# A change to a kernel

A Trainium2 kernel in Tile. Each change is traced through the code before it is run; then its result is given, and at the end why.

## The inputs

From the reference program:

~~~python
D_MODEL = 1024
BATCH = 1
SEQ = 256
DEPTH = 2
D_CONV = D_MODEL
CONV_GROUPS = 8
SHORT_CONV_K = 3
D_RNN = D_MODEL
RNN_HEADS = 4
RNN_HEAD_DIM = D_RNN // RNN_HEADS
RNN_CONV_K = 4
LRU_C = 8.0
N_BRANCH = 2
D_FF = 2816
D_IN = 3 * D_CONV + 2 * D_RNN + N_BRANCH * D_MODEL
SPLITS = (D_CONV, 2 * D_CONV, 3 * D_CONV, 3 * D_CONV + D_RNN, 3 * D_CONV + 2 * D_RNN)
ALPHA = (2.0 * DEPTH) ** 0.25
BETA = (8.0 * DEPTH) ** -0.25
LN_EPS = 1e-5
DEPTH_2 = 1
CHUNK = 64
QBLK = 128
EPS = 1e-6
REC_HEADS = 4
REC_DK = 128
REC_DV = 128
REC_W = REC_HEADS * REC_DV
ATT_HEADS = 8
ATT_DH = 64
ATT_W = ATT_HEADS * ATT_DH
IDX_HEADS = 8
IDX_DIM = 64
TOPK_MAX = 256
NUM_BUCKETS = 32
MAX_DISTANCE = 128
N_GROUPS = 4
EXPERTS_PER_GROUP = 4
N_EXPERTS = N_GROUPS * EXPERTS_PER_GROUP
TOP_K_EXPERTS = 2
D_EXPERT = 512
MIX_W = REC_W + ATT_W
D_IN_2 = int(sum(IN_SIZES))
IN_OFFSETS = tuple(int(o) for o in np.cumsum(IN_SIZES)[:-1])
_drawn_inputs = setup_inputs
def setup_inputs(seed=0):
    out = dict(first_inputs(seed))
    for name, value in second_inputs(seed + 1).items():
        if name != "x":
            out[name + "_2"] = value
    return out
def setup_inputs(seed=0):
    import zlib
    import numpy as np
    out = dict(_drawn_inputs(seed))
    spreads = {}
    factors = {'b_merge': 2.964,
     'rg_b': 6.037,
     'norm1_g_2': 3.137,
     'norm2_g_2': 8.0,
     'lb_logits_2': 8.0,
     'rec_out_g_2': 8.0,
     'q_norm_g_2': 8.0,
     'k_norm_g_2': 8.0,
     'idx_k_norm_g_2': 3.952,
     'idx_k_norm_b_2': 4.735,
     'attn_out_g_2': 8.0,
     'b_rg_2': 8.0,
     'b_re_2': 42.444}
    for name, (base, spread) in spreads.items():
        noise = np.random.default_rng([zlib.crc32(name.encode()), seed]).standard_normal(out[name].shape)
        drawn = base * np.exp(spread * noise) if base else spread * noise
        out[name] = __import__('jax').numpy.asarray(drawn.astype(out[name].dtype))
    for name, factor in factors.items():
        out[name] = (out[name] * factor).astype(out[name].dtype)
    return out
~~~

## The kernel

This version passes the check below. Parts that the changes do not touch are left out, as marked.

~~~python
import math
from collections import deque
from contextlib import ExitStack
import concourse.bass as bass
import concourse.tile as tile
from concourse import mybir
from concourse._compat import with_exitstack
F32 = mybir.dt.float32
F32R = mybir.dt.float32r
I32 = mybir.dt.int32
U8 = mybir.dt.uint8
AF = mybir.ActivationFunctionType
ALU = mybir.AluOpType
AX = mybir.AxisListType
PSUM = bass.MemoryType.PSUM
D = 1024
S = 256
DEPTH = 2
DFF = 2816
NPAIR = DFF // 128
ALPHA = (2.0 * DEPTH) ** 0.25
LN_EPS = 1e-5
EPS = 1e-6
NRAW = 5
NSPLIT = 6
NSTAG = 5
OFF_B, OFF_C, OFF_V, OFF_XR, OFF_YR, OFF_G = 0, 1024, 2048, 3072, 4096, 5120
Z_RQ, Z_RF, Z_RI, Z_RG, Z_AQ, Z_AK, Z_AV, Z_IQ, Z_IK = 0, 512, 1024, 1536, 2048, 2560, 3072, 3584, 4096
ZSEQ = (Z_RF, Z_RQ, Z_IK, Z_IQ, Z_AK, Z_AV, Z_RI, Z_RG)
V_BM, V_SC, V_RC, V_RCB, V_RGB, V_AP, V_LAYER = 0, 16, 40, 72, 80, 96, 104
V_BADA = 2 * V_LAYER
V_N1 = V_BADA + 48
V_N2 = V_N1 + 8
V_C = V_N2 + 8
V_LB = V_C + 8
NV = V_LB + 8
ADA = 16
GATES = (1, 1)
NEG = -1.0e30
BUCKETS = (8, 12, 16, 23, 32, 46, 64, 91)
BIG = 99.0
R_QG, R_KG, R_IG, R_IB, R_AO, R_RO, R_BR, R_C, NROW = 0, 64, 128, 192, 256, 768, 1280, 1300, 2324
C_IOTA, C_LT, C_MASK, C_SCAN, C_W4, NCONST = 128, 256, 384, 1408, 1664, 1668
LEVELS = (1, 2, 4, 8, 16, 32, 64)
def ada_block(l, j, p):
    n = 2 * l + j
    return ADA * n + p - 6 if n < 3 and 6 <= p < 6 + ADA else None
def weight_order():
    order = []
    def ffn(l, j):
        order.extend(("e1", l, j, q) for q in range(4))
        for p in range(2, NPAIR):
            order.extend([("w1", l, j, p, 0), ("w1", l, j, p, 1)])
            c = ada_block(l, j, p)
            if c is not None:
                order.append(("ada", c))
            if 2 <= p <= NPAIR - NSTAG + 1:
                order.append(("w2", l, j, p - 2))
        for k in range(NPAIR - NSTAG, NPAIR):
            order.append(("w2", l, j, k))
# ... lines 61 to 87 left out
    order.extend(("zt", Z_AQ, q) for q in range(4))
    for o in ZSEQ:
        if o == Z_IK:
            order.append(("zik",))
        else:
            order.extend(("zw" if o in (Z_IQ, Z_RF, Z_RQ) else "zt", o, i) for i in range(4))
    order.extend(("wout", k) for k in range(8))
    if len(order) % 2:
# ... lines 96 to 98 left out
def moe_order():
    def first(e):
        return [("m1", e, q) for q in range(4)] + [("m3", e, q) for q in range(4)]
    order = first(0)
    for e in range(16):
        if e < 15:
            order.extend(first(e + 1))
        order.extend(("m2", e, q) for q in range(4))
    return order
class Weights:
    def __init__(self, tc, blocks, order, raw_pool, split_pool):
        self.nc = tc.nc
        self.gp = 0
        self.blocks, self.order = blocks, order
        self.raw_pool, self.split_pool = raw_pool, split_pool
        self.nb = (len(order) + 1) // 2
        self.raw, self.split = {}, {}
        self.used = [0] * self.nb
        self.nload = self.nfree = self.nsplit = self.ntake = self.live = 0
    def load(self):
        while self.nload < self.nb and self.nload - self.nfree < NRAW:
            t = self.raw_pool.tile([128, 2048], F32, tag="raw", name="raw")
            self.nc.sync.dma_start(t, self.blocks[self.nload])
            self.raw[self.nload] = t
            self.nload += 1
    def use(self, h):
        self.used[h // 2] += 1
        while self.nfree < self.nb and self.used[self.nfree] == 2:
            del self.raw[self.nfree]
            self.nfree += 1
        self.load()
    def pump(self, n=1):
        while n > 0 and self.nsplit < len(self.order):
            h = self.nsplit
            kind = self.order[h][0]
            if kind in ("ada", "pad"):
# ... lines 135 to 137 left out
                continue
            if self.live >= NSPLIT or h // 2 not in self.raw:
                return
            r = self.raw[h // 2][:, (h % 2) * 1024:(h % 2) * 1024 + 1024]
            t = self.split_pool.tile([128, 2, 1024], F32R, tag="split", name="split")
            self.nc.scalar.copy(t[:, 0], r)
            eng = self.nc.gpsimd if self.gp and h % self.gp == 0 else self.nc.vector
            eng.tensor_sub(t[:, 1], r, t[:, 0].bitcast(F32))
# ... lines 146 to 150 left out
    def take(self, *key):
# ... lines 152 to 156 left out
        if key[0] == "ada":
            return self.raw[h // 2][:, (h % 2) * 1024:(h % 2) * 1024 + 1024]
        while h not in self.split:
            n = self.nsplit
            self.pump(1)
            assert self.nsplit > n, "weights run dry"
        return self.split.pop(h)
    def release(self, n=1):
        self.live -= n
    def release_raw(self):
        self.use(self.ntake - 1)
@with_exitstack
def kernel_body(ctx, tc, x, blocks, vecs, lnrows, consts, rows, bias_w, wr, out, stop=None):
# ... lines 170 to 172 left out
    cpool = ctx.enter_context(tc.tile_pool(name="cpool", bufs=1))
    raw_pool = ctx.enter_context(tc.tile_pool(name="rawp", bufs=NRAW))
    split_pool = ctx.enter_context(tc.tile_pool(name="splitp", bufs=NSPLIT))
    apool = ctx.enter_context(tc.tile_pool(name="apool", bufs=1))
    W = Weights(tc, blocks, order, raw_pool, split_pool)
    bg, bg2, bg3 = deque(), deque(), deque()
    def step(budget):
        for q in (bg, bg2, bg3):
            left = budget
            while q and left > 0:
                try:
                    left -= next(q[0])
                except StopIteration:
                    q.popleft()
    def flush():
        while bg or bg2 or bg3:
            step(0.01)
    def done(n=1, pump=None, work=1.45):
        W.release(n)
        W.pump(n if pump is None else pump)
        step(work)
    xres = apool.tile([128, 2, 1024], F32, name="xres")
    ident = cpool.tile([128, 128], F32, name="ident")
    vec = cpool.tile([128, NV], F32, name="vec")
    modc = cpool.tile([128, 48], F32, name="modc")
    lruc = cpool.tile([128, 2, 2, 8], F32, name="lruc")
    eps = cpool.tile([128, 2], F32, name="eps")
    tiny = cpool.tile([128, 1], F32, name="tiny")
# ... lines 201 to 208 left out
    p1 = s1.enter_context(tc.tile_pool(name="p1", bufs=1))
    acc_pool = ctx.enter_context(tc.tile_pool(name="accp", bufs=4, space=PSUM))
    mm_pool = ctx.enter_context(tc.tile_pool(name="mmp", bufs=2, space=PSUM))
    o_pool = ctx.enter_context(tc.tile_pool(name="op", bufs=2, space=PSUM))
    turn_ = [0, True]
    def o_tile(name="o"):
        return o_pool.tile([128, 512], F32, tag="o", name=name)
    def mm_tile():
        turn_[0] ^= 1
        if turn_[0] and turn_[1]:
            return o_tile("mmo")
        return mm_pool.tile([128, 512], F32, tag="mm", name="mm")
    def preload(func):
        nc.scalar.activation(tiny, eps[:, 0:1], func)
    def split_out(dst_hi, dst_lo, src):
        nc.scalar.copy(dst_hi, src)
        nc.vector.tensor_sub(dst_lo, src, dst_hi.bitcast(F32))
    def ws(ps, half, xT):
        w = half.rearrange("p h (k c) -> p h k c", k=8)
        for k in range(8):
            nc.tensor.matmul(ps, w[:, 0, k], xT[:, 0, k], start=(k == 0), stop=False)
            nc.tensor.matmul(ps, w[:, 0, k], xT[:, 1, k], start=False, stop=False)
            nc.tensor.matmul(ps, w[:, 1, k], xT[:, 0, k], start=False, stop=(k == 7))
    def group(keys, xT, then=None):
        ps = mm_tile()
        for q, key in enumerate(keys):
            half = W.take(*key)
            ws(ps[:, q * 256:q * 256 + 256], half, xT)
            (then or done)()
        return ps
    def tz(ps, T, half, q, xT):
        w = half.rearrange("p h (k c) -> p h k c", k=2)
        for kk in range(2):
            a = xT[:, :, 2 * q + kk, T * 128:T * 128 + 128]
            for hx, hw in ((0, 0), (0, 1), (1, 0)):
                nc.tensor.matmul(ps, a[:, hx], w[:, hw, kk], start=(q == 0 and kk == 0 and hx == 0 and hw == 0),
                                 stop=(q == 3 and kk == 1 and hx == 1))
    begun = []
    def begin(keys, xT):
        ps = [mm_tile(), mm_tile()]
        halves = []
        for q in range(4):
            halves.append(W.take(*keys[q]))
            tz(ps[0], 0, halves[q], q, xT)
        begun.append((ps, halves, xT))
    def finish(work=1.3):
        ps, halves, xT = begun.pop()
        for q in range(4):
            tz(ps[1], 1, halves[q], q, xT)
            done(1, work=work)
    def ts(acc, T, half, act, first, last):
        a = act[:, :, T * 128:T * 128 + 128]
        for hx, hw in ((0, 0), (0, 1), (1, 0)):
            for n in range(2):
                nc.tensor.matmul(acc[T][n], a[:, hx], half[:, hw, n * 512:n * 512 + 512],
                                 start=(first and hx == 0 and hw == 0), stop=(last and hx == 1))
    def new_xT():
        return apool.tile([128, 2, 8, 256], F32R, tag="xT", name="xT")
    def to_xT(xT, src, T, new=mm_tile):
        todo = []
        for j in range(2):
# ... lines 270 to 276 left out
        def after():
            for lo, ptv, hi in todo:
                nc.vector.tensor_sub(lo, ptv, hi.bitcast(F32))
        return after
    def load_ln(to, i):
        g = p1.tile([128, 2, 1024], F32, tag="lng", name="lng")
        nc.gpsimd.dma_start(g, bass.AP(tensor=lnrows.tensor, offset=lnrows.offset + i * 2048,
                                       ap=[[0, 128], [1, 2048]]).rearrange("p (a d) -> p a d", a=2))
        to.append(g)
    def ln_vec(T, acc, to, mid=None):
        g = to[0]
        s = p1.tile([128, 1024], F32, tag="grp4", bufs=1, name="lns")
        st = p1.tile([128, 2, 6], F32, tag="lnst", bufs=2, name="lnst")
        mv = p1.tile([128, 4], F32, tag="lnmv", bufs=2, name="lnmv")
# ... lines 291 to 303 left out
    def acc_tile():
        return acc_pool.tile([128, 512], F32, tag="acc", name="acc")
    def new_acc():
        return [[acc_tile() for _ in range(2)] for _ in range(2)]
    def tail(keys, acts, acc, vec_fn, tr_fn, xn=None, plan=None):
# ... lines 309 to 323 left out
        else:
            tr_fn(1, mm_tile)()
    def root(dst, ssum, scale):
        nc.scalar.activation(dst, ssum, AF.Sqrt, bias=eps[:, 1:2], scale=scale)
        nc.vector.reciprocal(dst, dst)
    def mod_row(dst, i):
        nc.gpsimd.dma_start(dst, bass.AP(tensor=mrow.tensor, offset=mrow.offset + i * 1024, ap=[[0, 128], [1, 1024]]))
    def rms_in(acc, g, xT):
        xn = {}
        def vec_fn(T, mid):
            ln_vec(T, acc, g, mid)
            t = p1.tile([128, 1024], F32, tag=("gely", "xc")[T], name="xn")
            ss = p1.tile([128, 2], F32, tag="lnmv2", bufs=2, name="ss")
            nc.scalar.activation(t, xres[:, T], AF.Square, accum_out=ss[:, 0:1])
            root(ss[:, 1:2], ss[:, 0:1], 1.0 / D)
            for n in range(2):
                sl = slice(n * 512, n * 512 + 512)
                nc.vector.scalar_tensor_tensor(t[:, sl], xres[:, T, sl], ss[:, 1:2], norm1[0][:, sl], op0=ALU.mult, op1=ALU.mult)
                nc.vector.tensor_add(t[:, sl], t[:, sl], norm1[1][:, sl])
            xn[T] = t
        return vec_fn, lambda T, new: to_xT(xT, xn[T], T, new)
    def ffn(l, j, xT, last):
# ... lines 346 to 349 left out
        if first < 3:
            cb = p1.tile([128, 1024], F32, tag="gr", name="cb")
            junk = p1.tile([128, 1024], F32, tag="gi", name="junk")
        else:
            bg.append(modulation())
        def pair(p):
            turn = [0]
            def then():
                W.release()
                turn[0] += 1
                if turn[0] == 1:
                    W.pump(1)
                    if p == 2:
                        turn_early()
            ps = group([("w1", l, j, p, 0), ("w1", l, j, p, 1)], xT, then)
            sl = p1.tile([128, 512], F32, tag="t512", bufs=3, name="sl")
            nc.scalar.activation(sl[:, 0:256], ps[:, 0:256], AF.Silu)
            h32 = p1.tile([128, 256], F32, tag="t256", bufs=4, name="h32")
            nc.vector.scalar_tensor_tensor(h32, ps[:, 256:512], 0.5, sl[:, 0:256], op0=ALU.mult, op1=ALU.mult)
            W.pump(1)
            ht = p1.tile([128, 2, 256], F32R, tag="h2k", bufs=8, name="ht")
# ... lines 371 to 381 left out
        pt = []
        sls = {}
        def early(T):
            sl = p1.tile([128, 512], F32, tag="t512", bufs=3, name="sl")
            nc.scalar.activation(sl[:, 0:256], eb[T][:, 0:256], AF.Silu)
            nc.vector.scalar_tensor_tensor(sl[:, 256:512], eb[T][:, 256:512], 0.5, sl[:, 0:256], op0=ALU.mult, op1=ALU.mult)
            sls[T] = sl
        def turn_early():
            pt = mm_tile()
            for T in range(2):
                for q in range(2):
                    o = q * 256 + T * 128
                    nc.tensor.transpose(pt[:, o:o + 128], sls[T][:, 256 + q * 128:384 + q * 128], ident)
            for q in range(2):
                ht = p1.tile([128, 2, 256], F32R, tag="h2k", bufs=8, name="ht")
                split_out(ht[:, 0], ht[:, 1], pt[:, q * 256:q * 256 + 256])
                hs[q] = ht
# ... lines 399 to 422 left out
    def mixer(l, xT):
        v0 = l * V_LAYER
        def col(o):
            return vec[:, v0 + o:v0 + o + 1]
        def early():
            eb = begun[0][0]
            ev = []
            def out(T):
                t = p1.tile([128, 512], F32, tag="t512", bufs=3, name="ev")
                nc.scalar.copy(t, eb[T])
                ev.append(t)
# ... lines 434 to 443 left out
        za = p1.tile([128, 2, 8, 256], F32R, tag="za", name="za")
        hg = p1.tile([128, 2, 8, 256], F32R, tag="hg", name="hg")
        for grp in range(2):
            b = 4 * grp
            gely = p1.tile([128, 4, 256], F32, tag="gely", name="gely")
            xc = p1.tile([128, 4, 256], F32, tag="xc", name="xc")
            gi = p1.tile([128, 4, 256], F32, tag="gi", name="gi")
            gr = p1.tile([128, 4, 256], F32, tag="gr", name="gr")
            aa = p1.tile([128, 4, 256], F32, tag="grp4", name="aa")
            xch = {}
            for i in (0, 2):
# ... lines 455 to 460 left out
                for q in range(2):
                    f = b + i + q
                    xp = p1.tile([128, 260], F32, tag="xp", bufs=2, name="xp")
# ... lines 464 to 469 left out
                    xh = p1.tile([128, 2, 256], F32R, tag="h2k", bufs=8, name="xch")
# ... lines 471 to 491 left out
            def lru(grp=grp, b=b, gely=gely, xc=xc, gi=gi, gr=gr, aa=aa):
# ... lines 493 to 498 left out
                for f in (0, 2):
                    a2 = p1.tile([128, 512], F32, tag="t512", bufs=3, name="a2")
# ... lines 501 to 520 left out
            for i in (0, 2):
                pcs = []
                for q in range(2):
# ... lines 524 to 531 left out
                    cs = p1.tile([128, 256], F32, tag="t256", bufs=4, name="cs")
                    nc.scalar.copy(cs, ps[:, 0:256])
                    pc = p1.tile([128, 260], F32, tag="xp", bufs=2, name="pc")
                    nc.vector.memset(pc[:, 0:2], 0.0)
                    nc.vector.tensor_mul(pc[:, 2:258], ps[:, 256:512], cs)
                    cv = p1.tile([128, 256], F32, tag="t256", bufs=4, name="cv")
# ... lines 538 to 559 left out
        held = {}
        def merge(i):
            ps, gs = held.pop(i)
            h = W.take("wor", l, i)
            ws(ps[:, 256:512], h, hg)
            done(1)
            m2 = p1.tile([128, 512], F32, tag="t512", bufs=3, name="m2")
            nc.vector.tensor_mul(m2, ps, gs)
            m1 = p1.tile([128, 256], F32, tag="t256", bufs=4, name="m1")
            nc.vector.tensor_add(m1, m2[:, 0:256], m2[:, 256:512])
            mt = p1.tile([128, 2, 256], F32R, tag="h2k", bufs=8, name="mt")
            split_out(mt[:, 0], mt[:, 1], m1)
            ms[i] = mt
        for i in range(8):
            ps = group([("in", l, OFF_G, 8 * q + i) for q in range(2)], xT)
            gs = p1.tile([128, 512], F32, tag="gs", bufs=2, name="gs")
# ... lines 576 to 598 left out
    def setup():
        z = cpool.tile([128, 6, 16], F32, name="sp")
# ... lines 601 to 627 left out
    def modulation():
# ... lines 629 to 632 left out
        ps = mm_tile()
        nc.tensor.transpose(ps[0:48, 0:128], modc, ident)
        mr = p1.tile([128, 512], F32, tag="t512", bufs=3, name="mr")
# ... lines 636 to 638 left out
        for tag, i in (("gi", 1), ("gr", 0)):
            t = p1.tile([128, 1024], F32, tag=tag, name="norm1")
# ... lines 641 to 643 left out
    def bias_rows():
        bw = p1.tile([128, 512], F32, tag="t512", bufs=3, name="bw")
        ext_s = p1.tile([128, 512], F32, tag="t512", bufs=3, name="ext_s")
        relb = p1.tile([32, 8], F32, name="relb")
# ... lines 648 to 650 left out
        ps = mm_tile()
# ... lines 652 to 679 left out
    p2 = s2.enter_context(tc.tile_pool(name="p2", bufs=1, reuse_waits="tile"))
    def t4(shape, dt=F32, name="t4"):
        return p2.tile(shape, dt, tag="t4", bufs=4, name=name)
    def t2(name="t2"):
        return p2.tile([128, 512], F32, tag="t2", bufs=4, name=name)
    mraw = t4([128, 1024], name="mraw")
    nc.gpsimd.dma_start(mraw, consts[:, C_MASK:C_MASK + 1024])
    scan1 = p2.tile([128, 128], F32, name="scan1")
    nc.gpsimd.dma_start(scan1, consts[:, C_SCAN:C_SCAN + 128])
    row = p2.tile([128, 256], F32, name="row")
    nc.gpsimd.dma_start(row, bass.AP(tensor=rows.tensor, offset=rows.offset, ap=[[0, 128], [1, 256]]))
    mask = p2.tile([128, 8, 128], U8, name="mask")
    lbc = p2.tile([128, 6, 4], F32, name="lbc")
    qs = p2.tile([128, 4, 256], F32, name="qs")
    ks = p2.tile([128, 4, 256], F32, name="ks")
    bs = p2.tile([128, 4, 256], F32, name="bs")
    kd = [p2.tile([128, 4, 256], F32, name=f"kd{i}") for i in range(2)]
    qd = [p2.tile([128, 4, 256], F32, name=f"qd{i}") for i in range(2)]
    atT = p2.tile([128, 2, 4, 128], F32, name="atT")
    a01 = p2.tile([128, 4, 128], F32, name="a01")
    vv = p2.tile([128, 2, 512], F32, name="vv")
    gate = p2.tile([128, 2, 512], F32, name="gate")
    av = p2.tile([128, 2, 512], F32, name="av")
    qT = p2.tile([128, 4, 256], F32, name="qT")
    kT = p2.tile([128, 4, 256], F32, name="kT")
    idx = p2.tile([128, 384], F32, name="idx")
    ikT = p2.tile([128, 256], F32, name="ikT")
    iw = p2.tile([128, 2, 8], F32, name="iw")
    gqk = p2.tile([128, 64], F32, name="gqk")
    def row_tile(o):
        r = t2("rowt")
        nc.gpsimd.dma_start(r, bass.AP(tensor=rows.tensor, offset=rows.offset + o, ap=[[0, 128], [1, 512]]))
        return r
    def prepare():
# ... lines 714 to 728 left out
        yield 1.2
    def transposes(dst, src, n):
        for i in range(n):
            nc.tensor.transpose(dst[:, i * 128:i * 128 + 128], src[:, i * 128:i * 128 + 128], ident)
    def index_keys(ikw):
        pt = mm_tile()
        transposes(pt, ikw, 2)
        ikd = t2("ikd")
        st = p2.tile([128, 2, 6], F32, name="ist")
        mv = p2.tile([128, 2, 4], F32, name="imv")
        for T in range(2):
# ... lines 740 to 745 left out
        for T in range(2):
# ... lines 747 to 749 left out
            nc.vector.scalar_tensor_tensor(
                ikd[:, T * 128:T * 128 + 128].rearrange("p (r d) -> p r d", r=2), a[:, None, :].to_broadcast([128, 2, 64]),
                mv[:, T, 3:4], row[:, None, R_IB:R_IB + 64].to_broadcast([128, 2, 64]), op0=ALU.mult, op1=ALU.add)
        yield BIG
        pt = mm_tile()
        transposes(pt, ikd, 2)
        nc.scalar.copy(ikT, pt[:, 0:256])
        yield 0.1
    def index_scores(iq):
        for T, nk, o, per in ((1, 256, 128, 2), (0, 128, 0, 4)):
            dst = idx[:, o:o + nk]
            for c in range(8 // per):
                ps = mm_tile()
                heads = [2 * per * (c // 2) + 2 * i + c % 2 for i in range(per)]
                for i, h in enumerate(heads):
                    p0 = 64 * (h % 2)
                    nc.tensor.matmul(ps[:, i * nk:i * nk + nk], iq[p0:p0 + 64, h // 2, T * 128:T * 128 + 128],
                                     ikT[p0:p0 + 64, 0:nk], start=True, stop=True)
                r = t2("relu")
                nc.scalar.activation(r, ps, AF.Relu, scale=0.125)
                for i, h in enumerate(heads):
# ... lines 771 to 779 left out
        mx = p2.tile([128, 2, 8], F32, name="mx")
        for _ in range(8):
# ... lines 782 to 787 left out
    def decay(f):
        for h in range(4):
            nc.vector.tensor_scalar(f[:, h], f[:, h], lbc[:, 5, h:h + 1], lbc[:, 4, h:h + 1], op0=ALU.mult, op1=ALU.add)
        nc.vector.tensor_scalar(ks, f, -1.0, 1.0, op0=ALU.mult, op1=ALU.add)
        yield 1.4
        nc.scalar.activation(f, f, AF.Ln)
        yield 1.0
        for h in range(4):
            for T in range(2):
                sl = slice(T * 128, T * 128 + 128)
                nc.vector.tensor_tensor_scan(bs[:, h, sl], scan1, f[:, h, sl], 0.0, op0=ALU.mult, op1=ALU.add)
        yield 1.4
    def flat(t):
        return t.rearrange("p h t -> p (h t)")
    def merge_level(n, lhs, rhs):
        for T in range(2):
            ps = mm_tile()
            sl = slice(T * 128, T * 128 + 128)
            for h in range(4):
                nc.tensor.matmul(ps[:, h * 128:h * 128 + 128], lhs[:, h, sl], rhs[:, h, sl], start=True, stop=True)
            nc.vector.copy_predicated(atT[:, T], mask[:, n:n + 1, :].to_broadcast([128, 4, 128]),
                                      ps.rearrange("p (h t) -> p h t", h=4))
    def across():
        K, Q = kd[1], qd[1]
        bc = bs.rearrange("p h (c t) -> p h c t", c=4)
        Kc, Qc = K.rearrange("p h (c t) -> p h c t", c=4), Q.rearrange("p h (c t) -> p h c t", c=4)
        nc.gpsimd.tensor_tensor(Kc[:, :, 0:2], bc[:, :, 0:2, 63:64].to_broadcast([128, 4, 2, 64]), bc[:, :, 0:2], op=ALU.subtract)
        nc.gpsimd.tensor_tensor(Kc[:, :, 0], Kc[:, :, 0], bc[:, :, 1, 63:64].to_broadcast([128, 4, 64]), op=ALU.add)
        nc.gpsimd.tensor_copy(Qc[:, :, 2], bc[:, :, 2])
        nc.gpsimd.tensor_tensor(Qc[:, :, 3], bc[:, :, 3], bc[:, :, 2, 63:64].to_broadcast([128, 4, 64]), op=ALU.add)
        k0, q1 = K[:, :, 0:128], Q[:, :, 128:256]
        nc.scalar.activation(k0, k0, AF.Exp)
# ... lines 820 to 822 left out
    def level_in(n):
        m = LEVELS[n]
        nb = 512 // m
        def halves(t):
            v = flat(t).rearrange("p (n w) -> p n w", w=2 * m)
            return v[:, :, 0:m], v[:, :, m:2 * m]
        bl, br = halves(bs)
        dl, dr = halves(kd[n % 2])[0], halves(qd[n % 2])[1]
        ref = bl[:, :, m - 1:m].to_broadcast([128, nb, m])
        if m > 1:
            nc.gpsimd.tensor_tensor(dl, ref, bl, op=ALU.subtract)
# ... lines 834 to 841 left out
    def levels():
        n = len(LEVELS)
        level_in(0)
        merge_level(n, ks, qs)
        yield BIG
        for i in range(n):
            if i + 1 < n:
# ... lines 849 to 851 left out
            yield 0.7
            yield BIG
            merge_level(i, kd[i % 2] if i else ks, qd[i % 2])
            yield BIG
        ps = mm_tile()
        for h in range(4):
            nc.tensor.matmul(ps[:, h * 128:h * 128 + 128], kd[1][:, h, 0:128], qd[1][:, h, 128:256], start=True, stop=True)
        nc.scalar.copy(a01.rearrange("p h t -> p (h t)"), ps)
        yield 0.1
    def head_rms(src, ss, H):
        sq = t2("sq")
        nc.scalar.activation(sq, src, AF.Square)
        nc.vector.tensor_reduce(ss, sq.rearrange("p (h d) -> p h d", h=H), axis=AX.X, op=ALU.add)
        root(ss, ss, H / 512.0)
    def by_head(t, H):
        return t.rearrange("p (h d) -> p h d", h=H)
    def recurrence(mixT):
        rs = []
        for T in range(2):
            ps = mm_tile()
            for h in range(4):
                o = ps[:, h * 128:h * 128 + 128]
                sl = slice(h * 128, h * 128 + 128)
                nc.tensor.matmul(o, atT[:, T, h], vv[:, T, sl], start=True, stop=(T == 0))
                if T:
                    nc.tensor.matmul(o, a01[:, h], vv[:, 0, sl], start=False, stop=True)
            ss = p2.tile([128, 4], F32, tag="ss4", bufs=2, name="ss4")
            head_rms(ps, ss, 4)
            r = t2("rec")
            nc.vector.tensor_tensor(by_head(r, 4), by_head(ps, 4), ss[:, :, None].to_broadcast([128, 4, 128]), op=ALU.mult)
            nc.vector.tensor_mul(r, r, gate[:, T])
            rs.append(r)
            yield BIG
        for T in range(2):
            pt = mm_tile()
            transposes(pt, rs[T], 4)
            sl = slice(T * 128, T * 128 + 128)
            split_out(mixT[:, 0, 0:4, sl], mixT[:, 1, 0:4, sl], by_head(pt, 4))
            yield 0.6
    def qk_norm(src, dst, g):
        for T in range(2):
            ss = p2.tile([128, 8], F32, tag="ss8", bufs=2, name="ss8")
            head_rms(src[:, T], ss, 8)
            sv = by_head(src[:, T], 8)
            nc.vector.tensor_tensor(sv, sv, ss[:, :, None].to_broadcast([128, 8, 64]), op=ALU.mult)
            if g is not None:
                nc.gpsimd.tensor_tensor(sv, sv, g[:, None, :].to_broadcast([128, 8, 64]), op=ALU.mult)
            yield 1.3
        yield BIG
        for T in range(2):
            pt = mm_tile()
            transposes(pt, src[:, T], 4)
            nc.scalar.copy(dst[:, :, T * 128:T * 128 + 128], by_head(pt, 4))
            yield 0.1
    def attention(mixT, oa):
        sums = p2.tile([128, 16], F32, name="sums")
        mxs = p2.tile([128, 16], F32, name="mxs")
        bts, lgs = {}, {}
        braw = []
        for i in range(2):
            b = t4([128, 4, 256], name="braw")
            nc.gpsimd.dma_start(b, bass.AP(tensor=scr.tensor, offset=scr.offset + 2048 * i + 127,
                                           ap=[[4095, 128], [512, 4], [1, 256]]))
            braw.append(b)
        def bias(h):
            b = braw[h // 4][:, h % 4]
            bm = p2.tile([128, 384], F32, tag="bm", bufs=2, name="bm")
            nc.gpsimd.tensor_add(bm[:, 0:128], b[:, 128:256], idx[:, 0:128])
            nc.gpsimd.tensor_add(bm[:, 128:384], b, idx[:, 128:384])
            bts[h] = bm
        def logits(h):
# ... lines 923 to 927 left out
            lg = p2.tile([128, 384], F32, tag="lg", bufs=2, name="lg")
# ... lines 929 to 935 left out
        def values(h):
            pt = mm_tile()
            transposes(pt, lgs.pop(h), 3)
            pT = p2.tile([128, 384], F32, tag="pT", bufs=2, name="pT")
            nc.scalar.copy(pT, pt[:, 0:384])
            return pT
        def products(h, pT):
            sl = slice(h * 64, h * 64 + 64)
            nc.tensor.matmul(oa[0][:, sl], pT[:, 0:128], av[:, 0, sl], start=True, stop=True)
            nc.tensor.matmul(oa[1][:, sl], pT[:, 128:256], av[:, 0, sl], start=True, stop=False)
            nc.tensor.matmul(oa[1][:, sl], pT[:, 256:384], av[:, 1, sl], start=False, stop=True)
        bias(0)
        bias(1)
        pv = {}
        yield BIG
        for h in range(10):
            if h < 8:
# ... lines 953 to 955 left out
            if h >= 2:
                products(h - 2, pv.pop(h - 2))
            yield 0.5
            if 1 <= h <= 8:
                pv[h - 1] = values(h - 1)
            yield 0.7
        nc.vector.reciprocal(sums, sums)
        sv = sums.rearrange("p (h t) -> p h t", t=2)
        ao = row_tile(R_AO)
        at = []
        for T in range(2):
            a = t2("att")
            nc.vector.tensor_tensor(by_head(a, 8), by_head(oa[T], 8), sv[:, :, T:T + 1].to_broadcast([128, 8, 64]), op=ALU.mult)
            ss = p2.tile([128, 8], F32, tag="ss8", bufs=2, name="ss8")
            head_rms(a, ss, 8)
            nc.vector.tensor_tensor(by_head(a, 8), by_head(a, 8), ss[:, :, None].to_broadcast([128, 8, 64]), op=ALU.mult)
            nc.vector.tensor_mul(a, a, ao)
            at.append(a)
            yield 2.4
        for T in range(2):
            pt = mm_tile()
            transposes(pt, at[T], 4)
            sl = slice(T * 128, T * 128 + 128)
            split_out(mixT[:, 0, 4:8, sl], mixT[:, 1, 4:8, sl], by_head(pt, 4))
            yield 0.6
    W.gp = 3
    WORK = 1.5
    def pair_ws(off, i):
        return group([("zw", off, i + q) for q in range(2)], xT, lambda: done(1, work=WORK))
    def z_ts(off):
        acc = [acc_tile() for _ in range(2)]
        for q in range(4):
            half = W.take("zt", off, q)
            for T in range(2):
                tz(acc[T], T, half, q, xT)
            done(1, work=WORK)
        return acc
    bg.append(prepare())
    aq = t4([128, 2, 512], name="aq")
    acc = begun[0][0]
    nc.scalar.copy(aq[:, 0], acc[0])
    finish(WORK)
    nc.scalar.copy(aq[:, 1], acc[1])
    iq = t4([128, 4, 256], name="iq")
    ff = t4([128, 4, 256], name="ff")
    ak = t4([128, 2, 512], name="ak")
    seen = set()
    for off in ZSEQ:
        seen.add(off)
        if off == Z_IK:
            ps = group([("zik",)], xT, lambda: done(1, work=WORK))
            ikw = t2("ikw")
            nc.scalar.copy(ikw[:, 0:256], ps[:, 0:256])
            bg.append(index_keys(ikw))
        elif off in (Z_IQ, Z_RF, Z_RQ):
            dst, func = {Z_IQ: (iq, AF.Copy), Z_RF: (ff, AF.Sigmoid), Z_RQ: (qs, AF.Silu)}[off]
            for i in (0, 2):
                ps = pair_ws(off, i)
                nc.scalar.activation(flat(dst[:, i:i + 2]), ps, func)
        else:
            acc = z_ts(off)
            if off == Z_RG:
                ro = row_tile(R_RO)
            for T in range(2):
                if off == Z_RG:
                    nc.scalar.activation(gate[:, T], acc[T], AF.Silu)
                    nc.gpsimd.tensor_mul(gate[:, T], gate[:, T], ro)
                else:
                    nc.scalar.copy({Z_AK: ak, Z_AV: av, Z_RI: vv}[off][:, T], acc[T])
        if off in (Z_IQ, Z_IK) and Z_IQ in seen and Z_IK in seen:
            bg.append(index_scores(iq))
        if off == Z_RF:
            bg2.append(decay(ff))
        if off in (Z_RF, Z_RQ) and Z_RF in seen and Z_RQ in seen:
            bg2.append(levels())
        if off == Z_AK:
            bg3.append(qk_norm(aq, qT, gqk))
            bg3.append(qk_norm(ak, kT, None))
    while bg3:
        step(1.2)
    turn_[1] = False
    mixT = new_xT()
    oa = [o_tile("oatt") for _ in range(2)]
    bg2.append(recurrence(mixT))
    bg.append(attention(mixT, oa))
    while bg2:
        step(1.2)
    acc = new_acc()
    nk = 8 - NSTAG
    for k in range(nk):
        h = W.take("wout", k)
        for T in range(2):
            ts(acc, T, h, mixT[:, :, k], k == 0, False)
            step(1.2)
        done(1, work=1.2)
    flush()
    W.gp = 0
    turn_[1] = True
    s2.close()
    s3 = ExitStack()
    p3 = s3.enter_context(tc.tile_pool(name="p3", bufs=1, reuse_waits="tile"))
    g1b = p3.tile([128, 1024], F32, tag="yg", bufs=2, name="g1b")
    a2b = p3.tile([128, 1024], F32, tag="yg", bufs=2, name="a2b")
    sh2b = p3.tile([128, 1024], F32, name="sh2b")
    g2b = p3.tile([128, 1024], F32, name="g2b")
    kc3 = p3.tile([128, 256], F32, name="kc3")
    w4 = p3.tile([128, 4], F32, name="w4")
    brow = p3.tile([128, 20], F32, name="brow")
    wrs = p3.tile([128, 8, 20], F32, name="wrs")
    ones = p3.tile([128, 128], F32, name="ones")
    h2s = p3.tile([128, 2, 2, 1024], F32R, name="h2s")
    lg = p3.tile([128, 2, 20], F32, name="rlg")
    rt = p3.tile([128, 40, 4], F32, name="rt")
    goh = p3.tile([128, 2, 4], F32, name="goh")
    cb = p3.tile([128, 2, 4], F32, name="cb")
    pos = p3.tile([128, 2, 4], F32, name="pos")
    over = p3.tile([128, 1], I32, name="over")
    Ps = p3.tile([128, 2, 4, 128], F32R, name="Ps")
    PTs = p3.tile([128, 4, 2, 128], F32R, name="PTs")
    cs = p3.tile([128, 4, 4], F32, name="cs")
# ... lines 1076 to 1084 left out
    def mix_vec(T, mid):
        if mid:
            mid()
        for n in range(2):
            sl = slice(n * 512, n * 512 + 512)
            t = p3.tile([128, 512], F32, tag="sl", bufs=3, name="mx")
            nc.vector.tensor_mul(t, acc[T][n], g1b[:, sl])
            nc.vector.tensor_add(xres[:, T, sl], xres[:, T, sl], t)
        hh = p3.tile([128, 2, 1024], F32, tag="xg", bufs=2, name="hh")
        h2 = hh[:, 0]
        ss = p3.tile([128, 2], F32, tag="ss", bufs=2, name="ss")
        nc.scalar.activation(h2, xres[:, T], AF.Square, accum_out=ss[:, 0:1])
        root(ss[:, 1:2], ss[:, 0:1], 1.0 / D)
        nc.vector.scalar_tensor_tensor(h2, xres[:, T], ss[:, 1:2], a2b, op0=ALU.mult, op1=ALU.mult)
        nc.vector.tensor_add(h2, h2, sh2b)
        h2s_[T] = hh
    slot = [0]
    def r4():
        slot[0] += 1
        return rt[:, slot[0] - 1]
    def first_max(v, oh):
        m, t = r4(), r4()
        nc.vector.tensor_reduce(m[:, 0:1], v, axis=AX.X, op=ALU.max)
        nc.vector.scalar_tensor_tensor(t, v, m[:, 0:1], w4, op0=ALU.is_equal, op1=ALU.mult)
        nc.vector.tensor_reduce(m[:, 1:2], t, axis=AX.X, op=ALU.max)
        nc.vector.tensor_scalar(oh, w4, m[:, 1:2], None, op0=ALU.is_equal)
        return m[:, 0:1]
    gmax = {}
    def route(T, new):
        hh = h2s_[T]
        for j in range(2):
            pt = mm_tile()
            transposes(pt, hh[:, 0, j * 512:j * 512 + 512], 4)
            nc.scalar.copy(hh[:, 1, j * 512:j * 512 + 512], pt)
        ps = mm_tile()
        for k in range(8):
            nc.tensor.matmul(ps[:, 0:20], hh[:, 1, k * 128:k * 128 + 128], wrs[:, k], start=(k == 0), stop=(k == 7))
        nc.scalar.copy(h2s[:, T, 0], hh[:, 0])
        def after():
            nc.vector.tensor_add(lg[:, T], ps[:, 0:20], brow)
            gmax[T] = first_max(lg[:, T, 0:4], goh[:, T])
            nc.vector.tensor_sub(h2s[:, T, 1], hh[:, 0], h2s[:, T, 0].bitcast(F32))
# ... lines 1127 to 1145 left out
    ksl = range(nk, 8)
    tail([("wout", k) for k in ksl], [mixT[:, :, k] for k in ksl], acc, mix_vec, route)
    if stop == 7:
        for T in range(2):
# ... lines 1150 to 1152 left out
    ps = mm_tile()
    nc.tensor.matmul(ps[:, 0:4], lt, goh[:, 0], start=True, stop=True)
    nc.tensor.matmul(ps[:, 4:8], lt, goh[:, 1], start=True, stop=False)
    nc.tensor.matmul(ps[:, 4:8], ones, goh[:, 0], start=False, stop=True)
    nc.tensor.matmul(ps[:, 8:12], ones, goh[:, 0], start=True, stop=False)
    nc.tensor.matmul(ps[:, 8:12], ones, goh[:, 1], start=False, stop=True)
    nc.vector.scalar_tensor_tensor(pos, ps[:, 0:8].rearrange("p (t g) -> p t g", t=2), 1.0, goh, op0=ALU.add, op1=ALU.mult)
    nc.vector.tensor_scalar(pos, pos, -1.0, None, op0=ALU.add)
    cnt = r4()
    nc.vector.tensor_reduce(cnt[:, 0:1], ps[:, 8:12], axis=AX.X, op=ALU.max)
    nc.vector.tensor_scalar(over, cnt[:, 0:1], 128.0, None, op0=ALU.is_gt)
    turn_[1] = False
    def place(g):
        for T in range(2):
            nc.vector.tensor_scalar(Ps[:, T, g], iota, pos[:, T, g:g + 1], None, op0=ALU.is_equal)
    def place_back(g):
        pt = mm_tile()
        for T in range(2):
            nc.tensor.transpose(pt[:, T * 128:T * 128 + 128], Ps[:, T, g].bitcast(F32), ident)
        for T in range(2):
            nc.tensor.matmul(pt[:, 256:260], Ps[:, T, g].bitcast(F32), cb[:, T], start=(T == 0), stop=(T == 1))
        nc.scalar.copy(cs[:, g], pt[:, 256:260])
        nc.scalar.copy(PTs[:, g], pt[:, 0:256].rearrange("p (t s) -> p t s", t=2))
    def experts(W, first):
        xgs, hes, hts, ys = {}, {}, {}, {}
        def gather(g):
            xg = p3.tile([128, 2, 8, 128], F32R, tag="xg", bufs=2, name="xg")
            for j in range(2):
                pt = mm_tile()
                for f in range(4):
                    sl = slice((4 * j + f) * 128, (4 * j + f) * 128 + 128)
                    o = pt[:, f * 128:f * 128 + 128]
                    for i in range(4):
                        nc.tensor.matmul(o, h2s[:, i // 2, i % 2, sl], Ps[:, i // 2, g], start=(i == 0), stop=(i == 3))
                split_out(xg[:, 0, 4 * j:4 * j + 4], xg[:, 1, 4 * j:4 * j + 4], pt.rearrange("p (k s) -> p k s", k=4))
            xgs[g] = xg
        def up(e):
            g = e // 4
            for w in ("m1", "m3"):
                ps = acc_pool.tile([128, 512], F32, tag="acc", name="hp")
# ... lines 1193 to 1201 left out
                if w == "m1":
                    s = p3.tile([128, 512], F32, tag="sl", bufs=3, name="sl")
# ... lines 1204 to 1209 left out
                else:
                    he = p3.tile([128, 512], F32, tag="he", bufs=2, name="he")
                    nc.vector.scalar_tensor_tensor(he, ps, cs[:, g, e % 4:e % 4 + 1], s, op0=ALU.mult, op1=ALU.mult)
                    hes[e] = he
        def turn(e):
            pt = mm_tile()
            he = hes.pop(e)
            transposes(pt, he, 4)
            ht = p3.tile([128, 2, 4, 128], F32R, tag="ht", bufs=2, name="ht")
            split_out(ht[:, 0], ht[:, 1], pt.rearrange("p (k s) -> p k s", k=4))
            hts[e] = ht
        def down(e):
            g, j = divmod(e, 4)
            if j == 0:
                ys[g] = [o_tile("y") for _ in range(2)]
            ht = hts.pop(e)
            for q in range(4):
                half = W.take("m2", e, q)
                for hx, hw in ((0, 0), (0, 1), (1, 0)):
                    for n in range(2):
                        nc.tensor.matmul(ys[g][n], ht[:, hx, q], half[:, hw, n * 512:n * 512 + 512],
                                         start=(j == 0 and q == 0 and hx == 0 and hw == 0), stop=(j == 3 and q == 3 and hx == 1))
                done(1, work=0.6)
        def scatter(g):
            yg = p3.tile([128, 1024], F32, tag="yg", bufs=2, name="ygs")
            yh = p3.tile([128, 2, 1024], F32R, tag="yh", name="yh")
# ... lines 1236 to 1268 left out
    def late():
        for g in range(1, 4):
            place(g)
# ... lines 1272 to 1277 left out
    with tc.If(flag > 0):
# ... lines 1279 to 1282 left out
        W = W2
# ... lines 1284 to 1289 left out
    def ws(w, c0):
        return w[:, c0:c0 + 128].reshape(8, 128, 128).transpose(1, 0, 2).reshape(128, 1024)
# ... lines 1292 to 1339 left out
def bucket_table(np):
    t = np.zeros((32, 512), np.float32)
    for u in range(384):
        rel = u - 255
        n = abs(rel)
        b = n if n < 8 else 7 + sum(n >= e for e in BUCKETS)
        t[b + (16 if rel > 0 else 0), u] = 1.0
    return t
# ... lines 1348 to 1354 left out
        same = (i[:, None] // (2 * m)) == (i[None, :] // (2 * m))
# ... lines 1356 to 1361 left out
def columns(v):
    return v.reshape(-1, 128).T
# ... lines 1364 to 1386 left out
def kernel(**inputs):
# ... lines 1388 to 1394 left out
    args = [nc.dram_tensor(k, v.shape, _mybir.dt.from_np(v.dtype), kind="ExternalInput").ap() for k, v in arrays.items()]
    args.append(nc.dram_tensor("out_0_dram", (1, S, D), F32, kind="ExternalOutput").ap())
# ... lines 1397 to 1401 left out
~~~

## The check

Each version is built for the chip and then run in the instruction-level simulator with its race detector on. The run must end, and the outputs must be finite and agree with the reference within bounds. A version can fail by a data race, a semaphore race, a deadlock, NaN or inf, wrong values, a read of memory that it has not written, or a refusal by the build. The simulator fills memory that was never written with NaN and refuses most reads of bytes that still belong to an earlier tile. Tile gives a tile its slot at its first write; tiles of one tag take their slots in the order in which the code first writes them, while other ready work may be reordered; a deadlock over slots is found when the kernel is built.

## Change 1, to the kernel above

~~~diff
--- before.py
+++ after.py
@@ -26,7 +26,8 @@
 NSTAG = 5
 OFF_B, OFF_C, OFF_V, OFF_XR, OFF_YR, OFF_G = 0, 1024, 2048, 3072, 4096, 5120
 Z_RQ, Z_RF, Z_RI, Z_RG, Z_AQ, Z_AK, Z_AV, Z_IQ, Z_IK = 0, 512, 1024, 1536, 2048, 2560, 3072, 3584, 4096
-ZSEQ = (Z_RF, Z_RQ, Z_IK, Z_IQ, Z_AK, Z_AV, Z_RI, Z_RG)
+ZSEQ = (Z_IK, Z_IQ, Z_RF, Z_RQ, Z_AK, Z_AV, Z_RI, Z_RG)
+ATT_AT = Z_RI
 V_BM, V_SC, V_RC, V_RCB, V_RGB, V_AP, V_LAYER = 0, 16, 40, 72, 80, 96, 104
 V_BADA = 2 * V_LAYER
 V_N1 = V_BADA + 48
@@ -858,15 +859,18 @@
             nc.tensor.matmul(ps[:, h * 128:h * 128 + 128], kd[1][:, h, 0:128], qd[1][:, h, 128:256], start=True, stop=True)
         nc.scalar.copy(a01.rearrange("p h t -> p (h t)"), ps)
         yield 0.1
-    def head_rms(src, ss, H):
+    def square_sums(src, ss, H):
         sq = t2("sq")
         nc.scalar.activation(sq, src, AF.Square)
         nc.vector.tensor_reduce(ss, sq.rearrange("p (h d) -> p h d", h=H), axis=AX.X, op=ALU.add)
+    def head_rms(src, ss, H):
+        square_sums(src, ss, H)
         root(ss, ss, H / 512.0)
     def by_head(t, H):
         return t.rearrange("p (h d) -> p h d", h=H)
     def recurrence(mixT):
-        rs = []
+        rs = t4([128, 2, 512], name="rs")
+        ss = p2.tile([128, 2, 4], F32, name="ss4")
         for T in range(2):
             ps = mm_tile()
             for h in range(4):
@@ -875,16 +879,20 @@
                 nc.tensor.matmul(o, atT[:, T, h], vv[:, T, sl], start=True, stop=(T == 0))
                 if T:
                     nc.tensor.matmul(o, a01[:, h], vv[:, 0, sl], start=False, stop=True)
-            ss = p2.tile([128, 4], F32, tag="ss4", bufs=2, name="ss4")
-            head_rms(ps, ss, 4)
-            r = t2("rec")
-            nc.vector.tensor_tensor(by_head(r, 4), by_head(ps, 4), ss[:, :, None].to_broadcast([128, 4, 128]), op=ALU.mult)
-            nc.vector.tensor_mul(r, r, gate[:, T])
-            rs.append(r)
-            yield BIG
+            r = rs[:, T]
+            nc.scalar.copy(r, ps)
+            square_sums(r, ss[:, T], 4)
+            nc.gpsimd.tensor_mul(gate[:, T], gate[:, T], r)
+            yield 0.6
+        root(ss, ss, 4 / 512.0)
+        for T in range(2):
+            r = by_head(rs[:, T], 4)
+            nc.vector.tensor_tensor(r, by_head(gate[:, T], 4), ss[:, T, :, None].to_broadcast([128, 4, 128]), op=ALU.mult)
+        yield BIG
+        yield BIG
         for T in range(2):
             pt = mm_tile()
-            transposes(pt, rs[T], 4)
+            transposes(pt, rs[:, T], 4)
             sl = slice(T * 128, T * 128 + 128)
             split_out(mixT[:, 0, 0:4, sl], mixT[:, 1, 0:4, sl], by_head(pt, 4))
             yield 0.6
@@ -903,7 +911,7 @@
             transposes(pt, src[:, T], 4)
             nc.scalar.copy(dst[:, :, T * 128:T * 128 + 128], by_head(pt, 4))
             yield 0.1
-    def attention(mixT, oa):
+    def attention(mix, oa):
         sums = p2.tile([128, 16], F32, name="sums")
         mxs = p2.tile([128, 16], F32, name="mxs")
         bts, lgs = {}, {}
@@ -956,25 +964,33 @@
             if h >= 2:
                 products(h - 2, pv.pop(h - 2))
             yield 0.5
+            if h == 7:
+                ao = row_tile(R_AO)
             if 1 <= h <= 8:
                 pv[h - 1] = values(h - 1)
             yield 0.7
         nc.vector.reciprocal(sums, sums)
         sv = sums.rearrange("p (h t) -> p h t", t=2)
-        ao = row_tile(R_AO)
-        at = []
-        for T in range(2):
-            a = t2("att")
+        at = t4([128, 2, 512], name="at")
+        ss = p2.tile([128, 2, 8], F32, name="ss16")
+        for T in range(2):
+            a = at[:, T]
             nc.vector.tensor_tensor(by_head(a, 8), by_head(oa[T], 8), sv[:, :, T:T + 1].to_broadcast([128, 8, 64]), op=ALU.mult)
-            ss = p2.tile([128, 8], F32, tag="ss8", bufs=2, name="ss8")
-            head_rms(a, ss, 8)
-            nc.vector.tensor_tensor(by_head(a, 8), by_head(a, 8), ss[:, :, None].to_broadcast([128, 8, 64]), op=ALU.mult)
-            nc.vector.tensor_mul(a, a, ao)
-            at.append(a)
-            yield 2.4
+            square_sums(a, ss[:, T], 8)
+            nc.gpsimd.tensor_mul(a, a, ao)
+            yield 1.2
+        root(ss, ss, 8 / 512.0)
+        for T in range(2):
+            a = by_head(at[:, T], 8)
+            nc.vector.tensor_tensor(a, a, ss[:, T, :, None].to_broadcast([128, 8, 64]), op=ALU.mult)
+        yield BIG
+        yield BIG
+        while not mix:
+            yield BIG
+        mixT = mix[0]
         for T in range(2):
             pt = mm_tile()
-            transposes(pt, at[T], 4)
+            transposes(pt, at[:, T], 4)
             sl = slice(T * 128, T * 128 + 128)
             split_out(mixT[:, 0, 4:8, sl], mixT[:, 1, 4:8, sl], by_head(pt, 4))
             yield 0.6
@@ -999,8 +1015,15 @@
     iq = t4([128, 4, 256], name="iq")
     ff = t4([128, 4, 256], name="ff")
     ak = t4([128, 2, 512], name="ak")
+    mix = []
     seen = set()
     for off in ZSEQ:
+        if off == ATT_AT:
+            while bg3:
+                step(1.2)
+            turn_[1] = False
+            oa = [o_tile("oatt") for _ in range(2)]
+            bg.append(attention(mix, oa))
         seen.add(off)
         if off == Z_IK:
             ps = group([("zik",)], xT, lambda: done(1, work=WORK))
@@ -1031,13 +1054,9 @@
         if off == Z_AK:
             bg3.append(qk_norm(aq, qT, gqk))
             bg3.append(qk_norm(ak, kT, None))
-    while bg3:
-        step(1.2)
-    turn_[1] = False
     mixT = new_xT()
-    oa = [o_tile("oatt") for _ in range(2)]
+    mix.append(mixT)
     bg2.append(recurrence(mixT))
-    bg.append(attention(mixT, oa))
     while bg2:
         step(1.2)
     acc = new_acc()
~~~

### Trace

1. The diff, in order.
- `ZSEQ` reordered to IK, IQ, RF, RQ, AK, AV, RI, RG. New constant `ATT_AT = Z_RI`.
- `head_rms` split into `square_sums` (tag `t2`) plus `root`.
- `recurrence`: `rs` is one `t4` tile [128,2,512] and `ss` one [128,2,4] tile. The PSUM result is copied to SBUF, `gate` is multiplied in place on GpSimd, and one root serves both T.
- `attention(mix, oa)`: `ao` is loaded at h == 7. `at` is a `t4` tile and `ss` is [128,2,8]. It waits on `while not mix` before taking `mixT`.
- Main loop: at Z_RI, `bg3` is drained, `turn_[1]` becomes False, `oa` is made and attention is queued. Afterwards `mix.append(mixT)`.

2. Does the reordered `ZSEQ` break the weight stream? `weight_order` and the main loop both iterate `ZSEQ`. Four AQ halves come first, taken by `begin` and released by `finish`. `zik` is next, one half, then IQ's 4 and so on. The total is unchanged; only parity inside the 2048-wide raw blocks shifts, and `h // 2`, `h % 2` handle any parity. The body of `take` and the host packing are partly left out. The printed lines give the same key sequence in both places.

3. Do producers still precede consumers in code order? `index_keys(ikw)` is appended at IK, and `index_scores(iq)` at IQ, when both are in `seen`. `bg` is a FIFO: prepare, index_keys, index_scores. `ikT` is written at the end of index_keys, before index_scores reads it. `decay(ff)` is appended after RF, `levels()` at RQ behind it in `bg2`. `decay` needs `lbc`, which is not written in the printed lines and may come from prepare. RF now comes later than before, by nine weight halves, each with a `step`, so prepare has had more steps. That question closes in the safe direction.

4. Early attention inputs at Z_RI. `av` was copied at Z_AV, before RI. `qT` and `kT` come from the two `qk_norm` generators appended at Z_AK, and `while bg3: step(1.2)` drains them before attention is appended. `idx` comes from index_scores, which sits ahead of attention in `bg`. `vv` and `gate` are not read by the printed attention lines; `logits` is partly left out. `scr` is read by the braw DMAs; `bias_rows`, partly left out, belongs to the earlier phase and still precedes them.

5. Tag `t4`, 4 slots, in first-write order: mraw, aq, iq, ff fill all four. `ak` is fifth, at Z_AK, and can take mraw's slot. Mraw's readers are in prepare, first in `bg`; its body is left out, but index_scores and everything behind it can only follow it, and by AK 17 or so steps have run. Then braw0 and braw1 are written at attention's first trip. By then aq and ak were last read by the drained qk_norm, and iq by the finished index_scores, so at least three slots have their releases behind them in code. The last two are `rs` and `at`, in either order. With the braws in two slots, two remain: one of the aq/ak/iq slots is free outright, and ff's follows its last printed reader, the scan in `decay`. `rs` comes after decay and levels in `bg2`. If `at` is first written while levels are still running, it still has the third slot. No cycle. Hidden `t4` use inside index_scores cannot be checked.

6. Tag `t2`, 4 slots. `ao` is now held from h == 7 until the second `nc.gpsimd.tensor_mul(a, a, ao)`. Other holders meanwhile: `ro`, whose two readers follow its load with no `step` between; and one `sq` from attention or recurrence, whose reduce follows at once. The old `rec` and `att` tiles, held across yields, are gone. At most about three are live, and ikw, ikd and relu precede attention in `bg`. It fits.

7. PSUM. `o_pool` has two banks and `oa` takes both. Could an "mmo" tile still be awaiting its reader later in code than oa's first write? The printed users in index_scores, merge_level, levels and group write and read their tile without a yield between. `z_ts` uses `acc`, two of four. With `turn_[1]` False, mm_tile serves only `mm_pool`; RI and RG never call `pair_ws`. `values` and `transposes` consume within one trip. `new_acc()` needs four acc banks after RG's copies, as before. Accumulating pairs such as oa[1]'s `start=True, stop=False` then `start=False` are adjacent in `products`, with no yield, so no other start in that bank falls between them.

8. `mixT` uses tag `xT`, bufs 1, so its slot opens only when `xT` has no more readers. `mixT = new_xT()` is after the loop, and attention's only use is `mixT = mix[0]` after the wait. If attention finishes early it yields BIG, leaving one trip per step, no endless loop: in the main loop `step` returns once the budget is spent. After `mix.append(mixT)` the condition is false. `while bg2` drains recurrence; the first wout products read k = 0, 1, 2, written as `0:4`. `flush()` completes attention before `tail` reads 3 to 7. Slice 3 comes from recurrence, 4 to 7 from attention.

9. Recurrence values. Before: ps · rsqrt · gate. Now r = ps, the sum of squares is taken from r, `gate = gate * r`, root with 4/512, `r = gate * ss`. Same product. `gate` holds silu times `ro`, issued before recurrence is appended. The GpSimd multiply reads `gate` and `rs`, both SBUF, which matters because the Trainium skill's PSUM page bars GpSimd from PSUM. The vector write of r comes after the GpSimd read of r; the shared tile gives Tile the WAR edge. `ss` is fully written by two reduces before `root(ss, ss, ...)`.

10. Attention values. a = oa / sums, squared sums first, then `a *= ao`, then times ss with 8/512. The square reads `a` before the GpSimd overwrite; Tile tracks that WAR too. `ao` does not enter the sum, as before. Shapes: `ss[:, T]` is [128,8], the reduce input [128,8,64]; `ss[:, T, :, None]` is [128,8,1], broadcast to 64. The PSUM operand oa[T] is on VectorE with the other input in SBUF, legal.

11. Could the two new `ss` tiles share a tag? `kd0` and `kd1` are both live, with bufs 1 and distinct only by name, so the name separates them; "ss4" and "ss16" differ. Space: `ss4` goes from two small slots to one, `ss16` adds 64 bytes. Growth is a few dozen bytes and the total cannot be formed.

12. Weighing. No fault was met. The riskiest new access is attention overlapping the RI/RG projections and `levels`, with `at` and `rs` in `t4`; it closes by `while bg3: step(1.2)` plus the FIFO in `bg`, and `while not mix` guards `mixT`. Left-out lines in prepare, index_scores and logits keep some doubt. A pass is expected.

Verdict before the run: it passes the check (chance of passing: 85 in 100).

### Result

The version passed the check.

## Why change 1 passed

A near version deadlocked:

~~~text
DeadlockException: Deadlock detected!
Tile raw_14155 (needed by I-14156, InstDMACopy from kernel.py::122) is waiting for a slot of tag 'raw' (without tag= or offset=, a tile's tag is its name) of pool 'rawp' (bufs=5); all of that tag's slots are held by raw_13592, raw_13698, raw_13784, raw_13900, raw_14009.
Tile sq_14096 (needed by I-14097, InstActivation from kernel.py::864) is waiting for a slot of tag 't2' of pool 'p2' (bufs=4); all of that tag's slots are held by att_14054, att_14067, rec_14079, rec_14094.
If the tiles on a line above must be live at the same time, raise bufs= for their tag or give some of them another tag.
  line 1418, in kernel: with _tile.TileContext(nc) as tc:
~~~

From that version to this one (the hunks that bear on the fault; 2 others are left out):

~~~diff
--- before.py
+++ after.py
@@ -870,5 +870,5 @@
         return t.rearrange("p (h d) -> p h d", h=H)
     def recurrence(mixT):
-        rs = []
+        rs = t4([128, 2, 512], name="rs")
         ss = p2.tile([128, 2, 4], F32, name="ss4")
         for T in range(2):
@@ -880,13 +880,12 @@
                 if T:
                     nc.tensor.matmul(o, a01[:, h], vv[:, 0, sl], start=False, stop=True)
-            r = t2("rec")
+            r = rs[:, T]
             nc.scalar.copy(r, ps)
             square_sums(r, ss[:, T], 4)
             nc.gpsimd.tensor_mul(gate[:, T], gate[:, T], r)
-            rs.append(r)
             yield 0.6
         root(ss, ss, 4 / 512.0)
         for T in range(2):
-            r = by_head(rs[T], 4)
+            r = by_head(rs[:, T], 4)
             nc.vector.tensor_tensor(r, by_head(gate[:, T], 4), ss[:, T, :, None].to_broadcast([128, 4, 128]), op=ALU.mult)
         yield BIG
@@ -973,16 +972,15 @@
         nc.vector.reciprocal(sums, sums)
         sv = sums.rearrange("p (h t) -> p h t", t=2)
-        at = []
+        at = t4([128, 2, 512], name="at")
         ss = p2.tile([128, 2, 8], F32, name="ss16")
         for T in range(2):
-            a = t2("att")
+            a = at[:, T]
             nc.vector.tensor_tensor(by_head(a, 8), by_head(oa[T], 8), sv[:, :, T:T + 1].to_broadcast([128, 8, 64]), op=ALU.mult)
             square_sums(a, ss[:, T], 8)
             nc.gpsimd.tensor_mul(a, a, ao)
-            at.append(a)
             yield 1.2
         root(ss, ss, 8 / 512.0)
         for T in range(2):
-            a = by_head(at[T], 8)
+            a = by_head(at[:, T], 8)
             nc.vector.tensor_tensor(a, a, ss[:, T, :, None].to_broadcast([128, 8, 64]), op=ALU.mult)
         yield BIG
~~~

The easiest place to break was slot pressure in tag `t2` (bufs=4), because attention now starts at `Z_RI` and can reach its two result tiles just as recurrence writes its own, and all four are held across yields. The wait at `while not mix` is not what held them in the failing build: `rec` tiles are written only after `mix.append(mixT)`.

The near version kept these results as `a = t2("att")` and `r = t2("rec")`. Its message lists the four holders of `t2` as two `att` and two `rec` tiles, while `sq` from `nc.scalar.activation(sq, src, AF.Square)` needs a fifth slot. The second `rec` cannot be released before its sum of squares is reduced, scaled and transposed, and that reduction reads the waiting `sq`. The `att` tiles are released only by transposes that come later in the code. The `raw` line is most likely the same stall seen from the weight stream.

The passing version puts both results in `t4`: `rs = t4([128, 2, 512], name="rs")` and `at = t4([128, 2, 512], name="at")`. With the two `braw` tiles that makes four long-lived tiles in four slots, after `mraw`, `aq`, `iq`, `ff` and `ak` have had their last readers. `t2` is left to short-lived tiles and the row tiles. The rule, one slot per live tile of a tag, is stated by the message.

On a chip. No chip run of this version is shown, and a pass in the simulator leaves that open.

The trace in hindsight. Step 6 decided it ("The old `rec` and `att` tiles, held across yields, are gone"), with step 5 for the new home. Step 5 holds: the two braws, `at` and `rs` take all four slots, three come from `aq`, `ak` and `iq`, and the fourth is `ff`'s, which it does name. Step 3's "by nine weight halves" is false: `zik` is one half and IQ takes four, so RF comes five halves later; the direction it argues from still holds. Step 7 is wrong to list `group` among the users with nothing between write and read: `group` calls `done`, which calls `step`, between its writes and its caller's read. This does no harm to `oa`, since every printed `group` call of the loop has returned and been read before `Z_RI`. Steps 3, 4 and 5 rested on left-out bodies of prepare, logits and index_scores; the pass settles step 5's doubt, over slots, at the build, and the others for the simulator only.

To carry over. When two generators are made to overlap or one gains a wait, count per tag every tile held across yields plus the scratch tile each still needs, and compare with bufs.
